# A change to a kernel

A Trainium2 kernel in raw Bass. Each change is traced through the code before it is run; then its result is given, and at the end why.

## The inputs

From the reference program:

~~~python
D_MODEL = 1024
BATCH = 1
SEQ = 1024
DEPTH = 1
DEC_BATCH = 1
DEC_SEQ = 64
PAST_LEN = 256
CHUNK = 64
Q_BLOCK = 128
MIX_WIDTH = D_MODEL
N_DIFF_HEADS = 4
DIFF_HEAD_DIM = 64
DIFF_WIDTH = N_DIFF_HEADS * 2 * DIFF_HEAD_DIM
N_DSA_HEADS = 8
N_DSA_KV_HEADS = 2
DSA_HEAD_DIM = 64
DSA_WIDTH = N_DSA_HEADS * DSA_HEAD_DIM
N_IDX_HEADS = 4
IDX_HEAD_DIM = 64
DSA_TOPK = 256
N_ATTN_HEADS = N_DIFF_HEADS + N_DSA_HEADS
NUM_BUCKETS = 32
MAX_DISTANCE = 256
D_FF = -(-8 * D_MODEL // (3 * 256)) * 256
IN_SIZES = (DIFF_WIDTH, DIFF_WIDTH, DIFF_WIDTH,
            DSA_WIDTH, N_DSA_KV_HEADS * DSA_HEAD_DIM, N_DSA_KV_HEADS * DSA_HEAD_DIM,
            N_IDX_HEADS * IDX_HEAD_DIM, IDX_HEAD_DIM, N_IDX_HEADS)
IN_WIDTH = sum(IN_SIZES)
RMS_EPS = 1e-6
NEG_INF = -1e30
kernel_name = "hymba_diffattn_dsa_streaming_step"
_drawn_inputs = setup_inputs
def setup_inputs(seed: int = 0) -> dict:
    key = jax.random.key(seed)
    ks = jax.random.split(key, 32)
    nrm = lambda k, s: jax.random.normal(k, s, dtype=jnp.float32)
    D = D_MODEL
    return {
        "x_prompt": nrm(ks[0], (BATCH, SEQ, D)),
        "x_sample": nrm(ks[1], (DEC_BATCH, DEC_SEQ, D)),
        "cache_diff_k": nrm(ks[2], (DEPTH, DEC_BATCH, PAST_LEN, N_DIFF_HEADS, 2 * DIFF_HEAD_DIM)),
        "cache_diff_v": nrm(ks[3], (DEPTH, DEC_BATCH, PAST_LEN, N_DIFF_HEADS, 2 * DIFF_HEAD_DIM)),
        "cache_dsa_k": nrm(ks[4], (DEPTH, DEC_BATCH, PAST_LEN, N_DSA_KV_HEADS, DSA_HEAD_DIM)),
        "cache_dsa_v": nrm(ks[5], (DEPTH, DEC_BATCH, PAST_LEN, N_DSA_KV_HEADS, DSA_HEAD_DIM)),
        "cache_dsa_kidx": nrm(ks[6], (DEPTH, DEC_BATCH, PAST_LEN, IDX_HEAD_DIM)),
        "c_prompt": nrm(ks[7], (BATCH, D)),
        "c_sample": nrm(ks[8], (DEC_BATCH, D)),
        "w_ada": nrm(ks[9], (DEPTH, D, 6 * D)) * (0.5 * D ** -0.5),
        "b_ada": nrm(ks[10], (DEPTH, 6 * D)) * 0.01,
        "g_pre_mix": 1.0 + 0.05 * nrm(ks[11], (DEPTH, D)),
        "g_post_mix": 1.0 + 0.05 * nrm(ks[12], (DEPTH, D)),
        "g_pre_ffn": 1.0 + 0.05 * nrm(ks[13], (DEPTH, D)),
        "g_post_ffn": 1.0 + 0.05 * nrm(ks[14], (DEPTH, D)),
        "w_in": nrm(ks[15], (DEPTH, D, IN_WIDTH)) * D ** -0.5,
        "lambda_q1": 0.1 * nrm(ks[16], (DEPTH, DIFF_HEAD_DIM)),
        "lambda_k1": 0.1 * nrm(ks[17], (DEPTH, DIFF_HEAD_DIM)),
        "lambda_q2": 0.1 * nrm(ks[18], (DEPTH, DIFF_HEAD_DIM)),
        "lambda_k2": 0.1 * nrm(ks[19], (DEPTH, DIFF_HEAD_DIM)),
        "g_subln": 1.0 + 0.05 * nrm(ks[20], (DEPTH, 2 * DIFF_HEAD_DIM)),
        "w_out": nrm(ks[21], (DEPTH, MIX_WIDTH, D)) * MIX_WIDTH ** -0.5,
        "w_gate_up": nrm(ks[22], (DEPTH, D, 2 * D_FF)) * D ** -0.5,
        "w_down": nrm(ks[23], (DEPTH, D_FF, D)) * D_FF ** -0.5,
        "rel_bias_table": 0.5 * nrm(ks[24], (NUM_BUCKETS, N_ATTN_HEADS)),
    }
def setup_inputs(seed=0):
    import zlib
    import numpy as np
    out = dict(_drawn_inputs(seed))
    spreads = {}
    factors = {'b_ada': 3.025,
     'g_post_mix': 3.801,
     'g_pre_ffn': 2.864,
     'g_post_ffn': 3.899,
     'g_subln': 4.458}
    for name, (base, spread) in spreads.items():
        noise = np.random.default_rng([zlib.crc32(name.encode()), seed]).standard_normal(out[name].shape)
        drawn = base * np.exp(spread * noise) if base else spread * noise
        out[name] = __import__('jax').numpy.asarray(drawn.astype(out[name].dtype))
    for name, factor in factors.items():
        out[name] = (out[name] * factor).astype(out[name].dtype)
    return out
~~~

## The kernel

This version passes the check below. Parts that the changes do not touch are left out, as marked.

~~~python
from contextlib import ExitStack
import math
import concourse.bass as bass
import numpy as np
from concourse import mybir
ALU = mybir.AluOpType
ACT = mybir.ActivationFunctionType
F32 = mybir.dt.float32
F32R = mybir.dt.float32r
BF16 = mybir.dt.bfloat16
ARENA = 207872
D = 1024
KB = D // 128
SEQ, DEC, PAST = 1024, 64, 256
TOK = SEQ + DEC
KEYS = SEQ + PAST + DEC
NT = 9
NH_D, NH_S, NH_I, DH = 4, 8, 4, 64
# ... lines 19 to 27 left out
BLOCKS = [("iq", 0, 2304, 128), ("ik", 0, 2560, 68), ("iq", 1, 2432, 128),
# ... lines 29 to 34 left out
NATURAL = [b for b, blk in enumerate(BLOCKS) if blk[0] in ("ik", "dk", "sk", "sv", "dv")]
QBLOCKS = [b for b, blk in enumerate(BLOCKS) if blk[0] in ("dq", "sq")]
TOPK_TILES = list(range(2, NT))
# ... lines 38 to 40 left out
def rows_of(t):
    return 128 if t < 8 else DEC
def nkeys(t):
    return 128 * (t + 1) if t < 8 else PAST + DEC
def key0(t):
    return 0 if t < 8 else SEQ
def key_blocks(t):
    return [(o, min(128, nkeys(t) - o)) for o in range(0, nkeys(t), 128)]
WORK0 = {}
_o = 0
for _t in TOPK_TILES:
    WORK0[_t] = _o
    _o += nkeys(_t)
WORK_N = _o
def kept(t):
    return min(256, SEQ // 4) if t < 8 else min(256, (PAST + DEC) // 4)
FACTORS = [2.0 ** k for k in (126, 64, 32, 16, 8, 4, 2, 1)]
BITS = 23
TINY = 2.0 ** -126
STEPS = 2 + len(FACTORS) + BITS
def dots_pairs(b, point):
    pairs = [(t, p) for t in {3: [2, 3, 4, 5], 4: [6, 7, 8]}.get(b, []) for p in range(2)]
    return pairs[point:point + 1] if point < 6 else pairs[6:]
def ada_after(b):
    return [ADA_FIRST + 2 * (b - 8), ADA_FIRST + 2 * (b - 8) + 1] if 8 <= b < 16 else []
ADA_PAIRS = [(j, ADA_FIRST // 2 + j) for j in range(ADA_FIRST // 2)]
# ... lines 67 to 72 stand in the diff
W_LOW = {73: (4, 5, 6, 7), 74: (3, 0, 1, 2)}
HID = FF // 128
PARTS = [(0, 256), (512, 288)]
PIECES = [(0, 0, 256), (1, 0, 224), (1, 224, 64)]
P11, P4, P12, P6, P7, P5, P3 = range(7)
# ... lines 78 to 87 left out
HD = D // 2
# ... lines 89 to 143 left out
def build(nc, I, O):
    ctx = ExitStack()
    with ctx:
        def sb(name, shape, dt=F32):
            return ctx.enter_context(nc.sbuf_tensor(name, shape, dt))
# ... lines 149 to 152 left out
        ident = sb("ident", [128, 128])
        identb = sb("identb", [128, 128], BF16)
        cols = sb("cols", [128, 97])
        pick = sb("pick", [128, 2])
        modT = sb("modT", [128, 48, 2])
        scaleA = sb("scaleA", [128, 2, KB, 2])
        gates = sb("gates", [128, 2, 2, KB])
        gaterow = sb("gaterow", [32, 128])
        subln = sb("subln", [128, 1])
        lamv = sb("lamv", [128, 4, DH])
        lam = sb("lam", [128, 8])
        iwn = sb("iwn", [128, NT, NH_I])
        stat = sb("stat", [128, 64])
        identn = sb("identn", [128, 128], BF16)
        count = sb("count", [128, len(TOPK_TILES)])
# ... lines 168 to 174 stand in the diff
        need = sb("need", [128, len(TOPK_TILES)])
        minus_half = sb("minus_half", [128, 1])
        base = [0]
        arena = ctx.enter_context(nc.sbuf_tensor("arena", [128, ARENA // 4], F32))
        A0 = arena_offset(nc, arena)
        def place(name, shape, dt, off):
            size = int(np.prod(shape[1:])) * (2 if dt == BF16 else 4)
            assert off + size <= ARENA, (name, off + size)
            t = nc.alloc_sbuf_tensor_at(name, shape, dt, offset=A0 + off)
            base[0] = off + size
            return t
# ... lines 186 to 190 left out
        work = place("work", [128, WORK_N], F32, 45312)
# ... lines 192 to 215 left out
        nat = then("nat", [128, 2, NT, 128])
        assert base[0] <= ARENA - 7680
        prow = place("prow", [97, 128], F32, base[0] - 512)
        work_off = 45312
        cachek = place("cachek", [128, 2, 704], F32, work_off)
        onehot = then("onehot", [BUCKETS, NREL])
# ... lines 222 to 227 stand in the diff
        ering = place("ering", [128, 4096], F32, 65536)
        e_second = ering[:, :].rearrange("p (j n) -> p j n", n=256)
        sc = then("sc", [128, 3, 2, 1024])
        aT = [then("aT0", [128, 2, 8, 128])]
        eqT = then("eqT", [128, 8, 128], BF16)
# ... lines 233 to 239 left out
        e_last = place("e_last", [128, 12, PAST + DEC], F32, 0)
# ... lines 241 to 244 left out
        nmax = sb("nmax", [128, 4, 2])
        rsum = sb("rsum", [128, 4, 2])
# ... lines 247 to 292 left out
        S = [ps(f"S{m}", 1024) for m in range(2)]
# ... lines 294 to 370 left out
        targets_set = sem("targets_set")
# ... lines 372 to 391 left out
        vchain = sem("vchain")
# ... lines 393 to 408 left out
        chunk_out = sem("chunk_out")
        nat_stored = [sem(f"nat_stored{i}") for i in range(2)]
# ... lines 411 to 416 left out
        score_acc = sem("score_acc")
# ... lines 418 to 421 left out
        def t_wait_free(eng, key):
            g = T_INDEX[key]
            if g >= 2:
                eng.wait_ge(t_freed[g % 2], g // 2)
            return T[g % 2]
        def t_wait_full(eng, key):
            g = T_INDEX[key]
            eng.wait_ge(t_filled[g % 2], g // 2 + 1)
            return T[g % 2]
# ... lines 431 to 433 left out
        def filled(key):
            return t_filled[T_INDEX[key] % 2]
        def freed(key):
            return t_freed[T_INDEX[key] % 2]
# ... lines 438 to 492 left out
        def nat_source(b, t):
            kind, h, _, w = BLOCKS[b]
            if kind == "dk":
                c = 128 * t if t < 8 else SEQ + PAST
                return keys_at(kTp, kTd, slice(0, 128), h, c, rows_of(t))
            return vT[0:w, 128 * t:128 * t + rows_of(t)]
        nat_slot = {b: i % 2 for i, b in enumerate(NATURAL)}
        nat_count = {b: i // 2 for i, b in enumerate(NATURAL)}
# ... lines 501 to 532 left out
        def step(s):
# ... lines 534 to 560 left out
        def _(sp):
# ... lines 562 to 601 left out
            def store_nat(b):
                prompt, sample, w = nat_outputs(b)
                for q in range(3):
                    t_wait_freed(sp, ("nat", b, q))
                s = nat_slot[b]
                sp.dma_start(prompt, nat[:, s, 0:8, 0:w]).then_inc(nat_stored[s], 16)
                sp.dma_start(sample, nat[0:DEC, s, 8, 0:w]).then_inc(nat_stored[s], 16)
# ... lines 609 to 614 left out
            for b in range(NB):
                if b == NB - 1:
                    sp.wait_ge(score_acc, NH_I * len(TOPK_TILES))
# ... lines 618 to 631 left out
                if b in QBLOCKS:
                    sp.wait_ge(chunk_out, 3 * (b + 1))
# ... lines 634 to 636 left out
            for s in range(2):
                sp.wait_ge(nat_stored[s], 32 * len([b for b in NATURAL if nat_slot[b] == s]))
                sp.wait_ge(q_stored[s], 16 * len(QBLOCKS) // 2)
            sp.wait_ge(r_stored, 16)
            sp.wait_ge(score_acc, NH_I * len(TOPK_TILES))
# ... lines 642 to 676 left out
            def load_decode_values(n):
# ... lines 678 to 682 left out
                else:
                    value = O["sv_s"] if sparse_part else O["dv_s"].rearrange("p h e -> p (h e)")
                    sp.dma_start(vsbd[0:DEC, 2, cols_], value).then_inc(ld_vfix, 16)
# ... lines 686 to 710 left out
            def load_rows(t):
                r = rows_of(t)
                if t >= 2:
                    t_wait_full(sp, ("f", t - 2, 1))
# ... lines 715 to 827 left out
        def _(pool):
            pool.memset(ident[:, :], 0.0).then_inc(consts, 1)
# ... lines 830 to 833 left out
            pool.tensor_copy(identb[:, :], ident[:, :]).then_inc(consts, 1)
# ... lines 835 to 837 left out
            for i in range(3):
                if i:
                    pool.wait_ge(pick_made, i)
                pool.tensor_tensor(pick[:, :], ident[:, 0:2] if i == 0 else pick[:, :],
                                   ident[:, 32 * i + 32:32 * i + 34], ALU.add).then_inc(pick_made, 1)
# ... lines 843 to 861 left out
            for i, t in enumerate(TOPK_TILES):
                n, k = nkeys(t), kept(t)
                pool.memset(target[:, 0, i:i + 1], float(k)).then_inc(targets_set, 1)
                pool.memset(target[:, 1, i:i + 1], float(2 * k - n - 1)).then_inc(targets_set, 1)
                pool.memset(target[:, 2, i:i + 1], float(n - k + 1)).then_inc(targets_set, 1)
            pool.memset(count[:, :], 0.0).then_inc(targets_set, 1)
# ... lines 868 to 872 left out
            for i in range(2):
                pool.wait_ge(nat_stored[i], 32 * len([b for b in NATURAL if nat_slot[b] == i]))
# ... lines 875 to 900 left out
            pool.tensor_tensor(fold[:, :], ident[:, 0:64], ident[:, 64:128], ALU.add).then_inc(consts, 1)
# ... lines 902 to 917 left out
        def _(act):
# ... lines 919 to 922 left out
            nc.scalar.activation(subln[:, :], cols[:, 96:97], ACT.Copy, scale=1.0 - LAM_INIT).then_inc(silu_done, 1)
            def split_w(b):
# ... lines 925 to 928 left out
                nc.scalar.activation(wh[:, b % 2, :, 0:n], wraw[:, b % 2, :, 0:n], ACT.Copy).then_inc(w_hi, 1)
# ... lines 930 to 936 left out
            def turned_half(t):
                key, r = ("x", t, 1), rows_of(t)
                bank = t_wait_full(act, key)
                nc.scalar.activation(xT[:, 4:8, 128 * t:128 * t + r],
                                     bank[:, :].rearrange("p (j r) -> p j r", r=128)[:, :, 0:r], ACT.Copy
                                     ).then_inc(freed(key), 1)
            def modulate_half(key, dst, norm, t):
                g, r = int(t == 8), rows_of(t)
                bank = t_wait_full(act, key)
                for j in range(4):
                    k = 4 + j
                    last = nc.scalar.activation(dst[:, t % 2, k, 0:r], bank[:, 128 * j:128 * j + r], ACT.Identity,
                                                scale=scaleA[:, norm, k, g:g + 1],
                                                bias=modT[:, 24 * norm + k, g:g + 1])
                last.then_inc(freed(key), 1)
            def high_x(k):
                act.wait_ge(vchain, 5 * (k // 2) + 3)
                for g, rows in enumerate((slice(0, SEQ), slice(SEQ, TOK))):
                    last = nc.scalar.activation(hTh[:, k, rows], xT[:, k, rows], ACT.Identity,
                                                scale=scaleA[:, 0, k, g:g + 1], bias=modT[:, k, g:g + 1])
                last.then_inc(x_hi, 1)
            def pair_row(i):
# ... lines 959 to 961 left out
                nc.scalar.activation(ada_pair[:, i % 2, :], T[i % 2][:, 0:ADA_W], ACT.Copy).then_inc(ada_out, 1)
            def row_out(i):
# ... lines 964 to 966 left out
                nc.scalar.activation(adarow[:, :], S[0][:, at:at + ADA_W], ACT.Copy).then_inc(ada_out, 1)
            def chunk_evac(b, c):
                kind, h, _, w = BLOCKS[b]
# ... lines 970 to 973 left out
                copy = lambda out, part=slice(0, 128), o=0, m=n, **kw: nc.scalar.activation(
                    out, bank[part, o:o + m], ACT.Copy, **kw)
                if kind == "iq":
                    last = copy(iqT[:, h, c0:c0 + n])
                elif kind == "dk":
# ... lines 979 to 984 stand in the diff
                else:
                    if kind in ("sk", "ik"):
                        for o, k, m in key_pieces(c0, n):
                            for half in range(2):
                                dst = slice(64 * half, 64 * half + 64)
                                if kind == "sk":
                                    for g in range(2):
                                        copy(keys_at(skDp, skDd, dst, g, k, m), slice(64 * g, 64 * g + 64), o, m)
                                else:
                                    copy(ikD[dst, k:k + m], slice(0, 64), o, m)
                    if c == 0:
                        prev = [p for p in NATURAL if p < b and BLOCKS[p][0] != "dk"]
                        if prev:
                            t_wait_full(act, ("nat", prev[-1], 2))
                    last = copy(vT[0:w, c0:c0 + n], slice(0, w))
                last.then_inc(chunk_out, 1)
# ... lines 1001 to 1008 left out
            for j in range(3):
                act.wait_ge(r_made, j + 1)
                nc.scalar.activation(rrow[:, 384 * j:384 * j + 384], r_bank(j), ACT.Copy).then_inc(r_out, 1)
# ... lines 1012 to 1022 left out
            def cache_out(j):
                bank = t_wait_full(act, ("cache", j))
                if j < 2:
                    for m in range(2):
                        last = nc.scalar.activation(kTd[:, 2 * j + m, 0:PAST],
                                                    bank[:, 256 * m:256 * m + 256], ACT.Copy)
                    last.then_inc(freed(("cache", j)), 1)
                else:
                    for half in range(2):
                        dst = slice(64 * half, 64 * half + 64)
                        for g in range(2):
                            nc.scalar.activation(skDd[dst, g, 0:PAST], bank[64 * g:64 * g + 64, 0:256],
# ... lines 1035 to 1055 stand in the diff
                        r, n = rows_of(t), nkeys(t)
                        for hh in range(2):
                            u = NH_I * (t - 2) + 2 * p + hh
                            act.wait_ge(dots_done, u + 1)
                            if u >= 2:
                                act.wait_ge(score_acc, u - 1)
                            nc.scalar.activation(relu[0:r, u % 2, 0:n], S[u % 2][0:r, 0:n], ACT.Relu, scale=SCALE
                                                 ).then_inc(relu_done, 1)
                    if c < 3 and (b, c) not in FIRST_CHUNKS:
                        chunk_evac(b, c)
                    if b == NB - 1 and c == 0:
                        act.wait_ge(lam_ready, 1)
# ... lines 1068 to 1075 stand in the diff
                    row_out(j)
            act_copy = lambda out, in_, **kw: nc.scalar.activation(out, in_, ACT.Copy, **kw)
            def prob_out(s, m, q):
                t, _, r, _ = step(s)
                key = ("p", s, m, q)
                blocks = key_blocks(t)[4 * q:4 * q + 4]
                bank = t_wait_full(act, key)
# ... lines 1083 to 1090 left out
                last.then_inc(freed(key), 1)
            def pair_out(s):
                t, i, r, _ = step(s)
                act.wait_ge(pv_done, s + 1)
                act_copy(oT[t][:, i, 0:r], PJ[s % 2][:, 0:r]).then_inc(pair_read, 1)
            def head_out(s):
                t, i, r, _ = step(s)
                bank = t_wait_full(act, ("o", s))
                act_copy(oT[t][:, i, 0:r], bank[:, 0:r], scale=subln[:, 0:1]).then_inc(freed(("o", s)), 1)
# ... lines 1100 to 1118 left out
            def square_m(t):
# ... lines 1120 to 1123 left out
                nc.scalar.activation(msb[0:r, t % 2, :], OUT[t % 2][0:r, :], ACT.Square,
                                     accum_out=mss[0:r, 0, t:t + 1]).then_inc(m_squared, 1)
            def square_x2(t):
                r = rows_of(t)
                act.wait_ge(x2_ready, t + 1)
                nc.scalar.activation(xt[0:r, t % 2, :], msb[0:r, t % 2, :], ACT.Square,
                                     accum_out=mss[0:r, 1, t:t + 1]).then_inc(x2_squared, 1)
            def equals_out(t):
                for key in eq_groups(t):
                    q = key[2]
                    blocks = key_blocks(t)[4 * q:4 * q + 4]
                    bank = t_wait_full(act, key)
# ... lines 1136 to 1142 left out
                    act_copy(eqT[:, 4 * q:4 * q + full, 0:rows_of(t)],
                             bank[:, 0:128 * full].rearrange("p (j r) -> p j r", r=128)[:, :, 0:rows_of(t)]
                             ).then_inc(freed(key), 1)
            for slot in range(SLOTS):
# ... lines 1147 to 1162 left out
                if s is not None:
                    _, _, r, n = step(s)
                    for m in range(2):
                        act.wait_ge(biased, 2 * s + m + 1)
                        p = probs(s, m)[0:r, 0:n]
                        nc.scalar.activation(p, p, ACT.Exp, scale=-1.0, bias=nmax[0:r, s % 4, m:m + 1],
                                             accum_out=rsum[0:r, s % 4, m:m + 1]).then_inc(exp_done, 1)
# ... lines 1170 to 1173 left out
            def rows_turned(t):
                g, r = int(t == 8), rows_of(t)
                c, at = (0, 128 * t) if t < 4 else (1, 128 * t - 512)
                for half in range(1 if t in ROWS_SHARED else 0, 2):
                    bank = t_wait_full(act, ("f", t, half))
# ... lines 1179 to 1183 left out
                    last.then_inc(freed(("f", t, half)), 1)
# ... lines 1185 to 1334 left out
            def square_left(j):
# ... lines 1336 to 1338 left out
                nc.scalar.activation(ysq[:, 0:HD], ylow[:, j, 0:HD], ACT.Square, scale=1.0 / 32.0,
                                     accum_out=mss[:, 0, 5 + j:6 + j]).then_inc(y_squared, 1)
# ... lines 1341 to 1355 left out
        def _(dve):
            chain = [0]
            def link(ins):
                chain[0] += 1
                ins.then_inc(vchain, 1)
                dve.wait_ge(vchain, chain[0])
            bank = t_wait_full(dve, ("params",))
            nc.vector.tensor_copy(cols[:, :], bank[:, 0:97]).then_inc(freed(("params",)), 1)
# ... lines 1364 to 1368 left out
            def turned_half(t, half):
                key, r = ("x", t, half), rows_of(t)
                bank = t_wait_full(dve, key)
                nc.vector.tensor_copy(xT[:, 4 * half:4 * half + 4, 128 * t:128 * t + r],
                                      bank[:, :].rearrange("p (j r) -> p j r", r=128)[:, :, 0:r]
                                      ).then_inc(freed(key), 1)
# ... lines 1375 to 1383 left out
            def modulated(i):
# ... lines 1385 to 1395 left out
                for kk in (k, k + 1):
                    if kk:
                        dve.wait_ge(x_lo, kk)
                    for g, rows in enumerate((slice(0, SEQ), slice(SEQ, TOK))):
                        last = nc.vector.tensor_scalar(xmod[:, rows], xT[:, kk, rows], scaleA[:, 0, kk, g:g + 1],
                                                       modT[:, kk, g:g + 1], ALU.mult, ALU.add)
                    link(last)
# ... lines 1403 to 1407 left out
            dve.wait_ge(ld_lam, 64)
            for i in range(2):
                link(nc.vector.tensor_tensor_reduce(out=lamv[:, 2 * i, :], in0=lamv[:, 2 * i, :],
                                                    in1=lamv[:, 2 * i + 1, :], scale=1.0, scalar=0.0, op0=ALU.mult,
                                                    op1=ALU.add, accum_out=lam[:, i:i + 1]))
# ... lines 1413 to 1468 stand in the diff
                t_wait_freed(dve, ("nat", 1, q))
            for t in TOPK_TILES:
# ... lines 1471 to 1476 stand in the diff
                        nc.vector.tensor_scalar(work[0:r, o:o + n], relu[0:r, u % 2, 0:n], w, None, ALU.mult
                                                ).then_inc(score_acc, 1)
                    else:
                        dve.wait_ge(score_acc, u)
# ... lines 1481 to 1494 stand in the diff
                                         ALU.add))
            link(nc.vector.scalar_tensor_tensor(
                out=scaleA[:, 1, :, :], in0=modT[:, 32:40, :], scalar=1.0,
                in1=cols[:, 24:32].rearrange("p (j a) -> p j a", a=1).broadcast_to([128, KB, 2]),
                op0=ALU.add, op1=ALU.mult))
            for i, (m0, c0) in enumerate(((16, 32), (40, 40))):
                link(nc.vector.tensor_tensor(
# ... lines 1502 to 1504 left out
            bank = t_wait_full(dve, ("gates",))
            nc.vector.tensor_copy(gaterow[:, :], bank[0:32, 0:128]).then_inc(freed(("gates",)), 1)
            dve.wait_ge(lam_ready, 2)
            link(nc.vector.scalar_tensor_tensor(out=lam[:, 5:6], in0=lam[:, 2:3], scalar=LAM_INIT, in1=lam[:, 3:4],
# ... lines 1509 to 1530 left out
            def compare(t):
# ... lines 1532 to 1538 left out
                nc.vector.tensor_scalar(eq[0:r, 0:n], x, rows_at(cand, i), None, ALU.is_equal).then_inc(eq_ready, 1)
                link(nc.vector.tensor_scalar(k, x, rows_at(cand, i), None, ALU.is_gt, ALU.add,
                                             accum_out=rows_at(count, i)))
# ... lines 1542 to 1553 left out
            def link_read(ins, n):
                ins.then_inc(rank_read, 1)
                dve.wait_ge(rank_read, n)
            def biases(s, m):
# ... lines 1558 to 1570 left out
                if m == 0 and s >= 4:
                    for key in prob_groups(s - 4)[-2:]:
                        t_wait_full(dve, key)
# ... lines 1574 to 1581 left out
                nc.vector.tensor_tensor_reduce(out=probs(s, m)[0:r, 0:n], in0=S[m][0:r, 0:n], in1=rev,
                                               scale=-1.0, scalar=3.0e38, op0=ALU.add, op1=ALU.min,
                                               accum_out=nmax[0:r, s % 4, m:m + 1]).then_inc(biased, 1)
# ... lines 1585 to 1596 left out
            def head_read(s):
# ... lines 1598 to 1600 left out
                if n > 2:
                    t_wait_full(dve, ("o", s - 2 if s % 8 >= 2 else s - 6))
# ... lines 1603 to 1652 left out
            def rows_first(t):
                g, r = int(t == 8), rows_of(t)
                c, at = (0, 128 * t) if t < 4 else (1, 128 * t - 512)
                bank = t_wait_full(dve, ("f", t, 0))
# ... lines 1657 to 1660 left out
                last.then_inc(freed(("f", t, 0)), 1)
# ... lines 1662 to 1795 left out
            t_wait_full(dve, ("f", NT - 2, 1))
# ... lines 1797 to 1823 left out
            t_wait_full(dve, ("f", NT - 1, 1))
# ... lines 1825 to 1845 left out
            def weight_sum(kk):
# ... lines 1847 to 1850 left out
                if s == 0:
                    dve.wait_ge(ld_wout[k // 3], 32)
                    ins = nc.vector.tensor_tensor(keep1[:, k, :], keep1[:, k, :], raw, ALU.subtract)
                elif s == 1:
                    dve.wait_ge(w_summed, sum_index(kk - HALF))
                    ins = nc.vector.tensor_tensor(keep2[:, k, :], raw, keep1[:, k, :], ALU.subtract)
                elif s == 2:
                    dve.wait_ge(s_lo, kk + 1)
                    dve.wait_ge(w_summed, sum_index(kk - HALF))
                    ins = nc.vector.tensor_tensor(keep1[:, k, :], keep2[:, k, :], raw, ALU.subtract)
                else:
                    dve.wait_ge(w_summed, sum_index(kk - 2 * HALF))
                    ins = nc.vector.tensor_tensor(keep2[:, k, :], keep2[:, k, :], raw, ALU.subtract)
                ins.then_inc(w_summed, 1)
            def low_step(kk):
# ... lines 1866 to 1872 left out
                if kept is None:
                    ins = nc.vector.tensor_tensor(lo[:, :], raw[:, 0:D], hi[:, 0:D].bitcast(F32), ALU.subtract)
                else:
                    nc.vector.tensor_tensor(lo[:, 0:HD], kept, hi[:, 0:HD].bitcast(F32), ALU.subtract)
                    ins = nc.vector.tensor_tensor(lo[:, HD:D], raw[:, HD:D], hi[:, HD:D].bitcast(F32), ALU.subtract)
                ins.then_inc(s_lo, 1)
# ... lines 1879 to 1976 left out
        def _(pe):
            pe.wait_ge(consts, 2)
            pe.wait_ge(ld_params, 16 * len(PARAM_ROWS))
            bank = t_wait_free(pe, ("params",))
            pe.transpose(bank[:, 0:97], prow[:, :], ident[0:97, 0:97]).then_inc(filled(("params",)), 1)
# ... lines 1982 to 2015 left out
            def transpose_x(t):
                r = rows_of(t)
                pe.wait_ge(xn_ready, t + 1)
                for half in range(2):
                    bank = t_wait_free(pe, ("x", t, half))
# ... lines 2021 to 2024 left out
                    last.then_inc(filled(("x", t, half)), 1)
# ... lines 2026 to 2048 left out
            def chunk(b, c, between):
# ... lines 2050 to 2052 left out
                pe.wait_ge(chunk_out, {5: 1, 6: 0}.get(i, i - 2) + 1)
# ... lines 2054 to 2076 left out
            def dots(t, p):
# ... lines 2078 to 2081 left out
                for o in range(0, n, 512):
                    m = min(512, n - o)
                    for hh in range(2):
                        part = slice(64 * hh, 64 * hh + 64)
                        last = pe.matmul(S[hh][0:r, o:o + m], iqT[part, p, 128 * t:128 * t + r],
# ... lines 2087 to 2089 left out
            def turn_cache(j):
                if j == 0:
                    pe.wait_ge(ld_cache, 96)
                bank = t_wait_free(pe, ("cache", j))
                for m in range(4):
                    i = m % 2
                    if j < 2:
                        h = 2 * j + m // 2
                        last = pe.transpose(bank[:, 128 * m:128 * m + 128], cachek[:, i, 128 * h:128 * h + 128],
                                            ident[:, :])
                    elif m < 2:
                        last = pe.transpose(bank[:, 128 * m:128 * m + 128], cachek[:, i, 512:640], ident[:, :])
# ... lines 2102 to 2107 stand in the diff
                    pe.wait_ge(chunk_out, 9)
                for c in range(4):
                    for pair in dots_pairs(b, 2 * c):
                        dots(*pair)
                    if c < 3 and (b, c) not in FIRST_CHUNKS:
# ... lines 2113 to 2130 stand in the diff
                    ada_products(j)
                for j in ada_after(b)[:1]:
                    ada_transposes(j, j)
            pe.wait_ge(gates_ready, 1)
            bank = t_wait_free(pe, ("gates",))
            pe.transpose(bank[0:32, 0:128], gates[:, :, :, :].rearrange("p a g k -> p (a g k)"), ident[:, :]
                         ).then_inc(filled(("gates",)), 1)
            def transpose_probs(key):
                _, s, m, q = key
                t, _, r, _ = step(s)
# ... lines 2141 to 2144 left out
                bank = t_wait_free(pe, key)
                for j, (o, w) in enumerate(key_blocks(t)[4 * q:4 * q + 4]):
                    last = pe.transpose(bank[0:w, 128 * j:128 * j + r], probs(s, m)[0:r, o:o + w], ident[0:r, 0:r])
                last.then_inc(filled(key), 1)
# ... lines 2149 to 2179 left out
            def turn_equals(t):
                r = rows_of(t)
                pe.wait_ge(eq_ready, t - 1)
                for key in eq_groups(t):
                    q = key[2]
                    bank = t_wait_free(pe, key)
# ... lines 2186 to 2188 left out
                    last.then_inc(filled(key), 1)
            def ranks(t, q, bank):
# ... lines 2191 to 2199 left out
                end = min(512 * q + 512, n)
# ... lines 2201 to 2232 left out
            for slot in range(SLOTS):
# ... lines 2234 to 2247 left out
                if s is not None and not sparse(s):
                    r = step(s)[2]
                    pe.wait_ge(o_ready, diff_count(s))
                    bank = t_wait_free(pe, ("o", s))
                    pe.transpose(bank[:, 0:r], ob[0:r, s % 2, :], ident[0:r, 0:r]).then_inc(filled(("o", s)), 1)
# ... lines 2253 to 2284 left out
            def turn_rows(t):
                r = rows_of(t)
                pe.wait_ge(x2n_ready, t + 1)
                for half in range(2):
                    bank = t_wait_free(pe, ("f", t, half))
# ... lines 2290 to 2293 left out
                    last.then_inc(filled(("f", t, half)), 1)
# ... lines 2295 to 2423 left out
    arrays, I, O = {}, {}, {}
    for name, arg, shape in INPUTS:
        arrays["in_" + name] = np.ascontiguousarray(inputs[arg]).reshape(shape)
        I[name] = nc.dram_tensor("in_" + name, shape, F32, kind="ExternalInput").ap()
# ... lines 2428 to 2434 left out
~~~

## The check

Each version is built for the chip and then run in the instruction-level simulator with its race detector on. The run must end, and the outputs must be finite and agree with the reference within bounds. A version can fail by a data race, a semaphore race, a deadlock, NaN or inf, wrong values, a read of memory that it has not written, or a refusal by the build. The simulator fills memory that was never written with NaN and refuses most reads of bytes that still belong to an earlier tile. The race detector takes semaphore waits and drains, with what follows from them, as order. Queue order serves between TensorE's matmuls and transposes, except in the row-tile case below; on another engine it does not order a compute instruction's write after an earlier compute instruction's read, whatever the distance. It also counts as data races, when nothing orders them, two engines on one PSUM bank and 32-partition quadrant, reads included; two matmuls from different row tiles of one tiling mode into one bank and quadrant; and two Pool instructions in which different Q7 cores both read or both write the same 16 partitions, the cores being counted from each operand's start partition. A wait on an engine's compute instruction covers its earlier compute instructions. Most reads of SBUF or PSUM bytes last written under another tensor's name are refused, padding included.

## Change 1, to the kernel above

~~~diff
--- before.py
+++ after.py
@@ -67,6 +67,12 @@
 FIRST_CHUNKS = [(0, 0), (0, 1), (0, 2), (1, 0), (1, 1)]
 def ada_turn(j):
     return (j - ADA_FIRST) // 2 + 1, j - 2 if j >= ADA_FIRST + 2 else None
+def nat_groups(b, c):
+    if b - 1 not in NATURAL:
+        return []
+    if b - 1 == NATURAL[0]:
+        return [0, 1, 2] if c == 3 else []
+    return [c] if c < 3 else []
 LAST = NT - 1
 W_ORDER = (4, 5, 6, 7, 3, 0, 1, 2)
 W_HIGH = {67: (4,), 68: (5,), 69: (6,), 70: (7,), 72: (3, 0), 73: (1, 2)}
@@ -168,7 +174,6 @@
         target = sb("target", [128, 4, len(TOPK_TILES)])
         cand = sb("cand", [128, len(TOPK_TILES)])
         least = sb("least", [128, len(TOPK_TILES)])
-        step_ = sb("step", [128, len(TOPK_TILES)])
         good = sb("good", [128, len(TOPK_TILES)])
         found = sb("found", [128, len(TOPK_TILES)])
         sign = sb("sign", [128, len(TOPK_TILES)])
@@ -222,6 +227,7 @@
         rrow = then("rrow", [12, NREL])
         tab = then("tab", [BUCKETS, 12])
         scrap = place("scrap", [128, WORK_N], mybir.dt.uint8, 168448)
+        scrap_first = place("scrap_first", [128, 1024], mybir.dt.uint8, 173824)
         vsbp = place("vsbp", [128, 8, 640], F32, vsbp_off)
         e_first = place("e_first", [128, 12, 128], F32, vsbp_off + 5 * 2560)
         eq = place("eq", [128, 1024], BF16, 63488)
@@ -979,6 +985,8 @@
                     for o, k, m in key_pieces(c0, n):
                         last = copy(keys_at(kTp, kTd, slice(0, 128), h, k, m), o=o, m=m)
                 elif kind in ("dq", "sq"):
+                    if c == 0 and b == QBLOCKS[0]:
+                        act.wait_ge(score_acc, NH_I * len(TOPK_TILES))
                     if c == 0 and q_count[b] > 0:
                         act.wait_ge(q_stored[q_slot[b]], 16 * q_count[b])
                     last = copy(qst[:, q_slot[b], c0:c0 + n], scale=SCALE)
@@ -1035,21 +1043,20 @@
                                                  ACT.Copy)
                         last = nc.scalar.activation(ikD[dst, SEQ:SEQ + PAST], bank[0:64, 256:512], ACT.Copy)
                     last.then_inc(freed(("cache", j)), 1)
-            def nat_out(b):
+            def nat_out(b, q):
                 s = nat_slot[b]
                 w = BLOCKS[b][3]
-                for q in range(3):
-                    bank = t_wait_full(act, ("nat", b, q))
-                    if q == 0 and nat_count[b] > 0:
-                        act.wait_ge(nat_stored[s], 32 * nat_count[b])
-                    nt, r = (4, 128) if q < 2 else (1, DEC)
-                    view = bank[0:r, 0:128 * nt].rearrange("p (t e) -> p t e", e=128)
-                    e = 64 if BLOCKS[b][0] == "ik" else 128
-                    if BLOCKS[b][0] == "ik":
-                        nc.scalar.activation(iwn[0:r, 4 * q:4 * q + nt, :], view[:, :, 64:68], ACT.Copy,
-                                             scale=NH_I ** -0.5)
-                    nc.scalar.activation(nat[0:r, s, 4 * q:4 * q + nt, 0:e], view[:, :, 0:e], ACT.Copy
-                                         ).then_inc(freed(("nat", b, q)), 1)
+                bank = t_wait_full(act, ("nat", b, q))
+                if q == 0 and nat_count[b] > 0:
+                    act.wait_ge(nat_stored[s], 32 * nat_count[b])
+                nt, r = (4, 128) if q < 2 else (1, DEC)
+                view = bank[0:r, 0:128 * nt].rearrange("p (t e) -> p t e", e=128)
+                e = 64 if BLOCKS[b][0] == "ik" else 128
+                if BLOCKS[b][0] == "ik":
+                    nc.scalar.activation(iwn[0:r, 4 * q:4 * q + nt, :], view[:, :, 64:68], ACT.Copy,
+                                         scale=NH_I ** -0.5)
+                nc.scalar.activation(nat[0:r, s, 4 * q:4 * q + nt, 0:e], view[:, :, 0:e], ACT.Copy
+                                     ).then_inc(freed(("nat", b, q)), 1)
             for b in range(NB):
                 for c in range(4):
                     for t, p in dots_pairs(b, 2 * c) + dots_pairs(b, 2 * c + 1) if c < 3 else dots_pairs(b, 6):
@@ -1068,8 +1075,8 @@
                         nc.scalar.activation(lam[:, 2:4], lam[:, 0:2], ACT.Exp).then_inc(lam_ready, 1)
                     if c < 3 and b == 2:
                         cache_out(c)
-                if b - 1 in NATURAL:
-                    nat_out(b - 1)
+                    for q in nat_groups(b, c):
+                        nat_out(b - 1, q)
                 if b and b + 2 < NB:
                     split_w(b + 2)
                 for j in ada_after(b):
@@ -1413,56 +1420,61 @@
             nc.vector.tensor_copy(lam[:, 4:5], lam[:, 0:1]).then_inc(lam_ready, 1)
             def rows_at(tile, i):
                 return tile[0:rows_of(TOPK_TILES[i]), i:i + 1]
-            def counted(j, i, least_score):
+            def count_pass(i, least_score, seen):
                 t = TOPK_TILES[i]
                 r, n, o = rows_of(t), nkeys(t), WORK0[t]
-                ins = nc.vector.tensor_scalar(scrap[0:r, o:o + n], work[0:r, o:o + n], least_score, None, ALU.is_ge, ALU.add,
-                                              accum_out=rows_at(count, i))
-                if t == TOPK_TILES[-1]:
+                return nc.vector.tensor_scalar(seen[0:r, 0:n], work[0:r, o:o + n], least_score, None, ALU.is_ge,
+                                               ALU.add, accum_out=rows_at(count, i))
+            def counted(i):
+                ins = count_pass(i, rows_at(cand, i), scrap[:, WORK0[TOPK_TILES[i]]:])
+                if i == len(TOPK_TILES) - 1:
                     link(ins)
                 else:
                     ins.then_inc(vchain, 1)
                     chain[0] += 1
-            def search_part(j, i):
-                if i == len(TOPK_TILES):
-                    search_update(j)
-                else:
-                    counted(j, i, 0.0 if j == 0 else TINY if j == 1 else rows_at(cand, i))
+            passed, wanted = S[1][:, 512:512 + len(TOPK_TILES)], S[1][:, 520:520 + len(TOPK_TILES)]
+            def first_seen(i):
+                return scrap_first if i < len(TOPK_TILES) - 1 else scrap[:, WORK0[TOPK_TILES[i]]:]
+            def count_signs(i):
+                if i == 0:
+                    dve.wait_ge(targets_set, 3 * len(TOPK_TILES) + 1)
+                col = slice(i, i + 1)
+                link(count_pass(i, 0.0, first_seen(i)))
+                link(nc.vector.tensor_tensor(good[:, col], count[:, col], target[:, 0, col], ALU.is_ge))
+                link(nc.vector.scalar_tensor_tensor(out=target[:, 3, col], in0=good[:, col], scalar=target[:, 1, col],
+                                                    in1=target[:, 2, col], op0=ALU.mult, op1=ALU.add))
+                link(nc.vector.tensor_scalar(sign[:, col], good[:, col], 2.0, -1.0, ALU.mult, ALU.add))
+            def flip(i):
+                t = TOPK_TILES[i]
+                r, n, o = rows_of(t), nkeys(t), WORK0[t]
+                link(nc.vector.tensor_scalar(work[0:r, o:o + n], work[0:r, o:o + n], rows_at(sign, i), None, ALU.mult))
+                link(count_pass(i, TINY, first_seen(i)))
             def search_update(j):
-                if j == 0:
-                    link(nc.vector.tensor_tensor(good[:, :], count[:, :], target[:, 0, :], ALU.is_ge))
-                    link(nc.vector.tensor_tensor(target[:, 3, :], good[:, :], target[:, 1, :], ALU.mult))
-                    link(nc.vector.tensor_tensor(target[:, 3, :], target[:, 3, :], target[:, 2, :], ALU.add))
-                    link(nc.vector.tensor_scalar(sign[:, :], good[:, :], 2.0, -1.0, ALU.mult, ALU.add))
-                    for i, t in enumerate(TOPK_TILES):
-                        r, n, o = rows_of(t), nkeys(t), WORK0[t]
-                        link(nc.vector.tensor_scalar(work[0:r, o:o + n], work[0:r, o:o + n], rows_at(sign, i), None,
-                                                     ALU.mult))
-                elif j == 1:
-                    link(nc.vector.tensor_tensor(found[:, :], count[:, :], target[:, 3, :], ALU.is_ge))
-                    link(nc.vector.memset(least[:, :], TINY))
+                f, q = j - 2, j - 2 - len(FACTORS)
+                if j == 1:
+                    link(nc.vector.tensor_copy(wanted, target[:, 3, :]))
+                    link(nc.vector.tensor_tensor(found[:, :], count[:, :], wanted, ALU.is_ge))
                     link(nc.vector.memset(cand[:, :], TINY * FACTORS[0]))
-                elif j < 2 + len(FACTORS):
-                    by = FACTORS[j - 2]
-                    link(nc.vector.tensor_tensor(good[:, :], count[:, :], target[:, 3, :], ALU.is_ge))
-                    link(nc.vector.tensor_scalar(good[:, :], good[:, :], by if by > 2.0 ** 25 else by - 1.0, 1.0,
+                    return
+                link(nc.vector.tensor_tensor(passed, count[:, :], wanted, ALU.is_ge))
+                if f < len(FACTORS) - 1:
+                    up, down = FACTORS[f + 1], FACTORS[f + 1] / FACTORS[f]
+                    link(nc.vector.tensor_scalar(passed, passed, up if FACTORS[f] > 2.0 ** 23 else up - down, down,
                                                  ALU.mult, ALU.add))
-                    if j < 1 + len(FACTORS):
-                        link(nc.vector.scalar_tensor_tensor(out=cand[:, :], in0=least[:, :], scalar=FACTORS[j - 1],
-                                                            in1=good[:, :], op0=ALU.mult, op1=ALU.mult))
-                    link(nc.vector.tensor_tensor(least[:, :], least[:, :], good[:, :], ALU.mult))
-                    if j == 1 + len(FACTORS):
-                        link(nc.vector.tensor_scalar(step_[:, :], least[:, :], 0.5, None, ALU.mult))
-                        link(nc.vector.tensor_tensor(cand[:, :], least[:, :], step_[:, :], ALU.add))
+                    link(nc.vector.tensor_tensor(cand[:, :], cand[:, :], passed, ALU.mult))
+                elif f == len(FACTORS) - 1:
+                    link(nc.vector.tensor_scalar(passed, passed, 1.0 - 1.0 / FACTORS[f], 1.0 / FACTORS[f], ALU.mult,
+                                                 ALU.add))
+                    link(nc.vector.tensor_tensor(least[:, :], cand[:, :], passed, ALU.mult))
+                    link(nc.vector.scalar_tensor_tensor(out=cand[:, :], in0=least[:, :], scalar=0.5, in1=least[:, :],
+                                                        op0=ALU.mult, op1=ALU.add))
                 else:
                     end = j == STEPS - 1
-                    link(nc.vector.tensor_tensor(good[:, :], count[:, :], target[:, 3, :], ALU.is_ge))
-                    link(nc.vector.scalar_tensor_tensor(out=good[:, :], in0=good[:, :], scalar=-1.0 if end else -0.5,
-                                                        in1=step_[:, :], op0=ALU.add, op1=ALU.mult))
-                    link(nc.vector.tensor_tensor(cand[:, :], cand[:, :], good[:, :], ALU.add))
-                    if not end:
-                        link(nc.vector.tensor_scalar(step_[:, :], step_[:, :], 0.5, None, ALU.mult))
-                    else:
+                    link(nc.vector.scalar_tensor_tensor(out=passed, in0=passed, scalar=-1.0 if end else -0.5,
+                                                        in1=least[:, :], op0=ALU.add, op1=ALU.mult))
+                    link(nc.vector.scalar_tensor_tensor(out=cand[:, :], in0=passed, scalar=0.5 ** (q + 1),
+                                                        in1=cand[:, :], op0=ALU.mult, op1=ALU.add))
+                    if end:
                         link(nc.vector.tensor_tensor(cand[:, :], cand[:, :], found[:, :], ALU.mult))
                         link(nc.vector.tensor_tensor(cand[:, :], cand[:, :], sign[:, :], ALU.mult))
             for q in range(3):
@@ -1471,6 +1483,10 @@
                 r, n, o = rows_of(t), nkeys(t), WORK0[t]
                 for hh in range(NH_I):
                     u = NH_I * (t - 2) + hh
+                    if t > TOPK_TILES[0] and hh == 0:
+                        count_signs(t - 3)
+                    if t > TOPK_TILES[0] and hh == 2:
+                        flip(t - 3)
                     dve.wait_ge(relu_done, u + 1)
                     w = iwn[0:r, t, hh:hh + 1]
                     if hh == 0:
@@ -1481,14 +1497,16 @@
                         nc.vector.scalar_tensor_tensor(out=work[0:r, o:o + n], in0=relu[0:r, u % 2, 0:n], scalar=w,
                                                        in1=work[0:r, o:o + n], op0=ALU.mult, op1=ALU.add
                                                        ).then_inc(score_acc, 1)
+                dve.wait_ge(score_acc, NH_I * (t - 1))
                 if t < 8:
-                    dve.wait_ge(score_acc, NH_I * (t - 1))
                     link(nc.vector.memset(work[0:64, o + n - 64:o + n], NEG))
-            dve.wait_ge(score_acc, NH_I * len(TOPK_TILES))
-            dve.wait_ge(targets_set, 3 * len(TOPK_TILES) + 1)
-            for j in range(STEPS):
-                for i in range(len(TOPK_TILES) + 1):
-                    search_part(j, i)
+            count_signs(len(TOPK_TILES) - 1)
+            flip(len(TOPK_TILES) - 1)
+            search_update(1)
+            for j in range(2, STEPS):
+                for i in range(len(TOPK_TILES)):
+                    counted(i)
+                search_update(j)
             dve.wait_ge(ada_cols, N_ADA)
             link(nc.vector.tensor_tensor(modT[:, 16:48, :], S[1][:, 0:64].rearrange("p (j g) -> p j g", g=2),
                                          cols[:, 64:96].rearrange("p (j a) -> p j a", a=1).broadcast_to([128, 32, 2]),
@@ -2102,6 +2120,14 @@
                     else:
                         last = pe.transpose(bank[0:64, 128 * m:128 * m + 128], cachek[:, i, 640:704], ident[:, :])
                 last.then_inc(filled(("cache", j)), 1)
+            def turn_block(v, q):
+                wv = BLOCKS[v][3]
+                pe.wait_ge(chunk_out, 3 * (v + 1))
+                bank = t_wait_free(pe, ("nat", v, q))
+                for t in range(4 * q, min(4 * q + 4, NT)):
+                    o = 128 * (t - 4 * q)
+                    last = pe.transpose(bank[0:rows_of(t), o:o + wv], nat_source(v, t), ident[0:wv, 0:wv])
+                last.then_inc(filled(("nat", v, q)), 1)
             for b in range(NB):
                 kind, _, _, w = BLOCKS[b]
                 if b == 3:
@@ -2113,18 +2139,10 @@
                         chunk(b, c, dots_pairs(b, 2 * c + 1))
                     if c < 3 and b == 2:
                         turn_cache(c)
+                    for q in nat_groups(b, c):
+                        turn_block(b - 1, q)
                 for j in ada_after(b - 1)[1:]:
                     ada_transposes(j, j)
-                if b - 1 in NATURAL:
-                    v = b - 1
-                    wv = BLOCKS[v][3]
-                    pe.wait_ge(chunk_out, 3 * (v + 1))
-                    for q in range(3):
-                        bank = t_wait_free(pe, ("nat", v, q))
-                        for t in range(4 * q, min(4 * q + 4, NT)):
-                            o = 128 * (t - 4 * q)
-                            last = pe.transpose(bank[0:rows_of(t), o:o + wv], nat_source(v, t), ident[0:wv, 0:wv])
-                        last.then_inc(filled(("nat", v, q)), 1)
                 for j in ada_after(b):
                     if j == ADA_FIRST:
                         pe.wait_ge(relu_done, NH_I * len(TOPK_TILES))
~~~

### Trace

**Step 1. The hunks.**
- `nat_groups(b, c)` is new: it says at which chunk slot the transposes of a NATURAL block run.
- `step_` is removed. `scrap_first` is placed at arena byte 173824, [128,1024] uint8.
- `chunk_evac` gains an ACT wait on `score_acc` 28 before the first Q block's `qst` write.
- `nat_out(b, q)` is split per q and moved inside the c loop, ahead of `split_w` and `row_out`.
- DVE search: `count_pass`, `counted`, `count_signs`, `flip` and `search_update` are rewritten. `passed` and `wanted` lie in `S[1]`, columns 512:519 and 520:527.
- Scoring loop: `count_signs(t-3)` and `flip(t-3)` run between heads. The `score_acc` wait becomes unconditional.
- PE: `turn_block(v, q)` is moved likewise inside the c loop, ahead of `ada_transposes`.

**Step 2. T ring order.** Does moving the nat keys break `T_INDEX`? At b=2 the old order was cache 0,1,2 then nat(1,0..2). The new one puts cache at c=0,1,2 and `[0, 1, 2] if c == 3`. Same order. Later blocks issue q=0,1,2 at c=0,1,2, still ascending. Visible ada work uses `S[0]`, `S[1]` and `adarow`, while the early `pair_row` use of T is untouched. PE and ACT call `nat_groups` at matching points, both after chunk c.

**Step 3. Deadlock through vT.** ACT at (b,0), for a block written to `vT`, waits `t_wait_full(act, ("nat", prev[-1], 2))`. If prev[-1] were b-1, that fill would now come at PE (b,2), after `chunk(b,2)`, which waits `chunk_out` 3b+1, the ACT evacuation being blocked. In the old text the fill came after all of b's chunks, so the same cycle would have closed there. The old code runs to its end, so no such adjacent pair exists in BLOCKS. With prev[-1] = b-2, the fill is at PE (b-1,2), before anything of b. For ik (block 1), b=2 is iq and all groups finish at c=3, before b=3.

**Step 4. turn_block against its inputs.** At (b,0) PE waits `chunk_out` 3b, all evacuations of b-1; ACT reaches those before it needs anything of PE's later turn. Bank reuse for q=2 needs q=0 freed, which ACT does at (b,0). At b=2, `chunk_out` 6 precedes the c=3 turns. The nat slot guard `q == 0 and nat_count[b] > 0` stays. SP's `store_nat` still waits for all three frees; its surrounding lines are partly left out, but nat production has only moved earlier.

**Step 5. The new ACT wait.** Can ACT block on `score_acc` 28 while DVE needs ACT? Dots pairs run in b=3 (4 tiles × 2) and b=4 (3 tiles × 2), so ACT has issued all 28 relus by b=4's c=2 slot, where both positions up to 5 are used. If QBLOCKS[0] is 5 or more, DVE finishes unaided. BLOCKS' middle is left out, so the index is unseen. DVE's other new early wait is `targets_set` 22 at `count_signs(0)`; Pool posts 3·7+1=22. The Pool lines before those memsets are partly left out. This leaves a residual risk, not a finding.

**Step 6. scrap_first bytes.** WORK_N = 384+512+640+768+896+1024+320 = 4544. `scrap` ends at 168448+4544=172992 and `scrap_first` covers 173824..174848, disjoint. Largest user is i=5, n=1024: fits exactly. i=6 uses `scrap` from 4224, 320 bytes, to the end. Who else owns 173824? The layout is left out, but the added wait guards `qst`. Is the guard sufficient? The last `scrap_first` write is in `flip(5)` at t=8, hh=2, before that head's `score_acc`. A wait for 28 covers it. After 28, only `scrap` is written, as in the old search.

**Step 7. Scoring loop hazards.** At t=3, hh=0, tile 2 has received four accumulations; the wait is NH_I*(3-1)... for the ending tile t=2 it is 4·1=4, and then the NEG memset is linked. At t=8 the ending wait is 28, so `count_signs(6)` reads complete scores. Every instruction in `count_signs` and `flip` is linked, so count, good, target, sign and work are ordered. `iwn` is read after the same frees as before. The relu ring is only delayed.

**Step 8. Initialisation.** `count[:, col]` is read over 128 partitions while the i=6 pass writes 64. Pool's memset covers the rest and `targets_set` is waited first. `target[:,3,col]` is written for all seven columns before the copy to `wanted`. `cand` is memset at j=1, `least` is written at f=7 before q=0 reads it, and `found` is set at j=1. No unwritten read.

**Step 9. PSUM operands.** `tensor_tensor(passed, count, wanted)` has one PSUM input; each later instruction reads `passed` with an SBUF `cand` or `least`. The PSUM page's limit of one tensor input from PSUM to VectorE holds everywhere, and the written dtype is F32. `passed` and `wanted` are separate columns and DVE owns both.

**Step 10. Bank collision.** `S[1]` columns 512 upward are its second 2 KiB bank. The last dots into it are read by relu u=27, and DVE waits `relu_done` 28 before the first write at `search_update(1)`. During the search, `row_out` reads `S[0]`, and the ada columns land in `S[1][:, 0:64]`, the first bank. The Trainium skill's PSUM page separates conflicts by bank and quadrant, so these do not meet. Attention products into `S[1]` come after PE's `gates_ready`, which depends on DVE work after the search and its linked instructions.

**Step 11. Exponent search values.** Start cand = 2^-126·2^126 = 1. f=0: up=2^64, down=2^-62; a pass gives 2^64 after rounding, a failure gives 2^-62 = TINY·2^64, as before. f=2: 2^16+2^-16 rounds to 2^16. f=3: 256-2^-8 is exact, and the sum is 256. f=6: up 2, down 0.5. f=7: factor 0.5·passed+0.5, giving the right `least`. The largest cand the exponent steps count with is 2^127, finite.

**Step 12. Mantissa search values.** Start 1.5·least. q=0: ±0.5·least·0.5, equal to the old (good-0.5)·step with step 0.5·least. Last j=32, q=22: (passed-1)·least·2^-23, equal to the old end step. `flip` precedes the TINY count, and `found` uses that count. The factor algebra for target, good·t1+t2, is unchanged.

**Step 13. Counting loop.** `counted(0..5)` increment `vchain` without waits and touch disjoint scrap slices and count columns; `counted(6)` links, covering them before `search_update`. The `high_x` waits on `vchain` use early values only and lie before the altered region.

**Step 14. Weighing.** No fault is shown. Riskiest is `scrap_first` on arena bytes in use elsewhere; the line closing it is `act.wait_ge(score_acc, NH_I * len(TOPK_TILES))`, with the unseen QBLOCKS[0] and the layout as the remaining doubts. The forecast is a pass; the likeliest miss would be a race on those bytes or a hang at that wait.

Verdict before the run: it passes the check (chance of passing: 80 in 100).

### Result

The version passed the check. It also gave the right result on a Trainium2 chip.

## Why change 1 passed

A near version failed with a data race:

~~~text
RaceCondition: Single-core race (core 0)
WRITE(qst_78) without proper synchronization with prior op WRITE(scrap_first_87) which is DVE instruction #140, but this WRITE is only synchronized with DVE instructions through #134.
[cut]
~~~

From that version to this one:

~~~diff
--- before.py
+++ after.py
@@ -1434,9 +1434,11 @@
                     chain[0] += 1
             passed, wanted = S[1][:, 512:512 + len(TOPK_TILES)], S[1][:, 520:520 + len(TOPK_TILES)]
+            def first_seen(i):
+                return scrap_first if i < len(TOPK_TILES) - 1 else scrap[:, WORK0[TOPK_TILES[i]]:]
             def count_signs(i):
                 if i == 0:
                     dve.wait_ge(targets_set, 3 * len(TOPK_TILES) + 1)
                 col = slice(i, i + 1)
-                link(count_pass(i, 0.0, scrap_first))
+                link(count_pass(i, 0.0, first_seen(i)))
                 link(nc.vector.tensor_tensor(good[:, col], count[:, col], target[:, 0, col], ALU.is_ge))
                 link(nc.vector.scalar_tensor_tensor(out=target[:, 3, col], in0=good[:, col], scalar=target[:, 1, col],
@@ -1447,5 +1449,5 @@
                 r, n, o = rows_of(t), nkeys(t), WORK0[t]
                 link(nc.vector.tensor_scalar(work[0:r, o:o + n], work[0:r, o:o + n], rows_at(sign, i), None, ALU.mult))
-                link(count_pass(i, TINY, scrap_first))
+                link(count_pass(i, TINY, first_seen(i)))
             def search_update(j):
                 f, q = j - 2, j - 2 - len(FACTORS)
~~~

The easiest break is `scrap_first`, at arena byte 173824. The message shows that `qst` shares bytes with it; the `qst` placement itself is not printed. ACT's only printed guard is `act.wait_ge(score_acc, NH_I * len(TOPK_TILES))`, a wait for 28. Of DVE's own work, a DVE increment covers none that comes later, so every `scrap_first` write must precede increment 28.

`return scrap_first if i < len(TOPK_TILES) - 1 else scrap[:, WORK0[TOPK_TILES[i]]:]` ensures that. The last `scrap_first` write is then in `flip(5)`, run at t=8, hh=2, before increments 27 and 28. `count_signs(6)` and `flip(6)` follow increment 28, but write `scrap` bytes 4224 to 4543, ending at arena byte 172992, below `scrap_first`.

The near version sent those two passes to `scrap_first` as well. After the last accumulation come four linked instructions of `count_signs(6)` and two of `flip(6)`. If #134 is that accumulation, #140 is the `TINY` count of `flip(6)`, which likely is the pass blamed: `qst` was ordered only through #134. The rule comes from the check's text and the message: a semaphore wait on a compute instruction's increment covers that engine's compute instructions up to it, not later ones.

The trace in hindsight. The forecast was right. Step 6 decided it: it placed the last `scrap_first` write in `flip(5)`, ahead of increment 28, and sent i=6 to `scrap`, exactly what the near version lacked.

Step 10 is false in "The last dots into it are read by relu u=27". Tile 8 has n=320, so u=27 reads `S[1]` columns 0 to 319, in the first bank. The second bank was last read by u=23, tile 7, n=1024. The wait for `relu_done` 28 covers that too, so the conclusion stands.

Step 9 is inexact in "each later instruction reads `passed` with an SBUF `cand` or `least`": the two `tensor_scalar` forms read `passed` as their only tensor. The limit of one PSUM tensor input still holds.

Steps 3, 5 and 6 rested partly on left-out lines: BLOCKS and the arena layout. The pass settles the hang doubt at the new ACT wait and the doubt over other owners of those bytes, as far as the check sees.

To carry over. When scratch shares bytes with a buffer released by a semaphore count, find the last scratch write in issue order, including passes left for the final tile after the loop, and check that it precedes the increment that meets the wait.
